# A change to a kernel

A Trainium2 kernel in raw Bass. Each change is traced through the code before it is run; then its result is given, and at the end why.

## The inputs

From the reference program:

~~~python
D_MODEL = 1024
BATCH = 1
SEQ = 512
DEPTH = 1
DEC_BATCH = 8
DEC_SEQ = 8
PAST_LEN = 4096
PAGE_SIZE = 128
N_META = 16
NORM_EPS = 1e-6
CONV_A_DIM = D_MODEL
CONV_A_W = 3
SSD_INNER = 2 * D_MODEL
SSD_HEADDIM = 64
SSD_HEADS = SSD_INNER // SSD_HEADDIM
SSD_STATE = 128
SSD_GROUPS = 4
SSD_HPG = SSD_HEADS // SSD_GROUPS
SSD_CONV_W = 4
SSD_CONV_DIM = SSD_INNER + 2 * SSD_GROUPS * SSD_STATE
SSD_CHUNK = 128
IN_DIM = 3 * CONV_A_DIM + SSD_INNER + SSD_CONV_DIM + SSD_HEADS + 2 * D_MODEL
PEER_HEADS = 8
N_KEYS = 128
N_EXPERTS = N_KEYS * N_KEYS
PEER_TOPK = 16
PEER_QDIM = 256
PEER_HALF = PEER_QDIM // 2
PEER_BLOCK = 256
kernel_name = 'hybrid_shortconv_ssd_peer_step'
_drawn_inputs = setup_inputs
def setup_inputs(seed: int = 0) -> dict:
    key = jax.random.key(seed)
    ks = jax.random.split(key, 32)
    f32 = jnp.float32
    nrm = lambda k, shape, scale: jax.random.normal(k, shape, f32) * scale
    dt_init = jnp.exp(jax.random.uniform(ks[10], (DEPTH, SSD_HEADS), f32, math.log(1e-3), math.log(1e-1)))
    return {
        'x_prompt': nrm(ks[0], (BATCH, SEQ, D_MODEL), 1.0),
        'x_sample': nrm(ks[1], (DEC_BATCH, DEC_SEQ, D_MODEL), 1.0),
        'state_conv_a': nrm(ks[2], (DEPTH, DEC_BATCH, CONV_A_W - 1, CONV_A_DIM), 1.0),
        'state_conv_ssd': nrm(ks[3], (DEPTH, DEC_BATCH, SSD_CONV_W - 1, SSD_CONV_DIM), 1.0),
        'state_ssm': nrm(ks[4], (DEPTH, DEC_BATCH, SSD_HEADS, SSD_HEADDIM, SSD_STATE), 0.1),
        'meta_tokens': nrm(ks[5], (N_META, D_MODEL), 1.0),
        'norm_mix_w': 1.0 + nrm(ks[6], (DEPTH, D_MODEL), 0.02),
        'w_in': nrm(ks[7], (DEPTH, D_MODEL, IN_DIM), D_MODEL ** -0.5),
        'conv_a_w': nrm(ks[8], (DEPTH, CONV_A_W, CONV_A_DIM), CONV_A_W ** -0.5),
        'w_a_out': nrm(ks[9], (DEPTH, CONV_A_DIM, D_MODEL), CONV_A_DIM ** -0.5),
        'ssd_conv_w': nrm(ks[11], (DEPTH, SSD_CONV_W, SSD_CONV_DIM), SSD_CONV_W ** -0.5),
        'ssd_conv_b': nrm(ks[12], (DEPTH, SSD_CONV_DIM), 0.01),
        'ssd_dt_bias': dt_init + jnp.log(-jnp.expm1(-dt_init)),
        'ssd_a_log': jnp.log(jax.random.uniform(ks[13], (DEPTH, SSD_HEADS), f32, 1.0, 16.0)),
        'ssd_d': 1.0 + nrm(ks[14], (DEPTH, SSD_HEADS), 0.1),
        'ssd_norm_w': 1.0 + nrm(ks[15], (DEPTH, SSD_INNER), 0.02),
        'w_ssd_out': nrm(ks[16], (DEPTH, SSD_INNER, D_MODEL), SSD_INNER ** -0.5),
        'w_o': nrm(ks[17], (DEPTH, D_MODEL, D_MODEL), D_MODEL ** -0.5),
        'norm_ffn_w': 1.0 + nrm(ks[18], (DEPTH, D_MODEL), 0.02),
        'peer_w_q': nrm(ks[19], (DEPTH, D_MODEL, PEER_HEADS * PEER_QDIM), D_MODEL ** -0.5),
        'peer_sub_keys': nrm(ks[20], (DEPTH, PEER_HEADS, 2, N_KEYS, PEER_HALF), PEER_HALF ** -0.5),
        'peer_u': nrm(ks[21], (DEPTH, N_EXPERTS, D_MODEL), D_MODEL ** -0.5),
        'peer_v': nrm(ks[22], (DEPTH, N_EXPERTS, D_MODEL), PEER_HEADS ** -0.5),
        'norm_final_w': 1.0 + nrm(ks[23], (D_MODEL,), 0.02),
    }
def setup_inputs(seed=0):
    import zlib
    import numpy as np
    out = dict(_drawn_inputs(seed))
    spreads = {}
    factors = {'ssd_conv_b': 3.666, 'ssd_norm_w': 8.775, 'norm_final_w': 24.361, 'norm_ffn_w': 12.853}
    for name, (base, spread) in spreads.items():
        noise = np.random.default_rng([zlib.crc32(name.encode()), seed]).standard_normal(out[name].shape)
        drawn = base * np.exp(spread * noise) if base else spread * noise
        out[name] = __import__('jax').numpy.asarray(drawn.astype(out[name].dtype))
    for name, factor in factors.items():
        out[name] = (out[name] * factor).astype(out[name].dtype)
    return out
~~~

## The kernel

This version passes the check below. Parts that the changes do not touch are left out, as marked.

~~~python
from contextlib import ExitStack
import concourse.bass as bass
from concourse import mybir
ALU = mybir.AluOpType
ACT = mybir.ActivationFunctionType
AX = mybir.AxisListType
F32 = mybir.dt.float32
F32R = mybir.dt.float32r
BF16 = mybir.dt.bfloat16
F16 = mybir.dt.float16
U32 = mybir.dt.uint32
P = 128
D = 1024
KT = D // P
N_META, SEQ = 16, 512
# ... lines 16 to 18 left out
T = TP + TS
HF = T // 2
HP = TP - HF
TK = T - N_META
HK = TK // 2
EPS = 1e-6
HEADS, HEADDIM, STATE = 32, 64, 128
GROUPS, HPG = 4, 8
GW = HPG * HEADDIM
XT = 2 * D // P
CT = XT + 2 * GROUPS
HA, HS = 2, 3
C0 = N_META - 2 * HA
HC = (T - C0) // 2
LA = HA + TP + DEC_B * (HA + DEC_L)
LS = HS + TP + DEC_B * (HS + DEC_L)
CHUNKS = [(0, N_META)] + [(N_META + P * c, P) for c in range(SEQ // P)] + [(TP, TS)]
NC = len(CHUNKS)
# ... lines 37 to 42 stand in the diff
T_ROWS, T_HALF = TK - P, TK - P - HALF
TT = [(T_ROWS, PH)] + [(t, PH) for t in range(0, T_HALF, P)] + [(T_HALF, PH // 2)]
assert T_HALF % P == 0 and T_HALF <= ND
TB = 16
TW_ = TB // 2
NB = ND // TB
SB = 2 * TB
GI = 8
NG = NKEYS // GI
LOWEST = -3.0e38
# ... lines 53 to 59 stand in the diff
UB = [(b + 1) * (TAIL - 1 - M_LEAD) // NB - b * (TAIL - 1 - M_LEAD) // NB for b in range(NB)]
M_BLOCK = [M_LEAD + sum(UB[:b]) for b in range(NB + 1)]
M_GATE = M_BLOCK[-1]
# ... lines 63 to 65 left out
assert sum(UG_FIRST) == UG
UG_ALL = 9
M_RING = M_TILE[3] + 9
PICK_LAG = 4
ROW_LAG = 3
N_PICK = PH * TOPK
N_ROW = N_PICK + N_PICK // SPREAD
DOTS_T = [0, 26, 26, 26, 12]
# ... lines 74 to 82 left out
RECTS = [(0, 1, 16), (1, 4, 8), (4, 8, 4), (8, TOPK, 2)]
PLACES = [sum((b - a) * w for a, b, w in RECTS[:r]) for r in range(len(RECTS) + 1)]
N_CAND = PLACES[-1]
assert all((i + 1) * (w + 1) > TOPK for a, b, w in RECTS for i in range(a, b))
assert all(w == TOPK >> r and PLACES[r] % w == 0 for r, (a, b, w) in enumerate(RECTS))
SEARCH = 6 * 2 * PH * (NKEYS + 192) + 6 * PH * (N_CAND + 192) + 1400 + 2 * 6400
N_DT, N_XBC, N_A, N_Z, N_GB, N_GA, N_AO, N_SO, N_WO, N_WQ = 1, CT, 3 * KT, XT, KT, KT, KT, 2 * KT, KT, 2 * KT
# ... lines 90 to 94 left out
Q_RAW = 4
XR = -(-T // P)
# ... lines 97 to 125 left out
    after = DOTS_U + DOTS_V
    d0 = N_PICK + sum(after[:u + 1])
    return range(d0, d0 + after[u + 1])
def sums_of(i):
    return range(max(i - I_SUM, 0) * N_ROW // (NKEYS - I_SUM), max(i - I_SUM + 1, 0) * N_ROW // (NKEYS - I_SUM))
def rows_in_order():
    use = [(k, M_TILE[j] + (i + 1) * UT[j] // (n + 1))
           for j, n in enumerate(DOTS_T) for i, k in enumerate(range(sum(DOTS_T[:j]), sum(DOTS_T[:j + 1])))]
    use += [(k, M_BLOCK[b] + UB[b]) for b in range(NB) for k in dots_of(b)]
    use += [(k, TAIL + (k - N_PICK) * 2 * GI // (N_ROW - N_PICK)) for k in range(N_PICK, N_ROW)]
# ... lines 136 to 142 stand in the diff
def slot_of(j):
    if j < J_RING:
        return j % UG
# ... lines 146 to 158 left out
def trunk(nc, xT, x_rows, units, keys, cols, heads, hist_a, hist_s, ssm_in, rows_u, rows_v,
# ... lines 160 to 165 left out
    with ExitStack() as ctx:
        def at(name, off, shape, dt=F32):
# ... lines 168 to 172 left out
        def sem(name):
            return ctx.enter_context(nc.semaphore(name))
# ... lines 175 to 193 left out
        iota = const("iota", [P, P])
# ... lines 195 to 205 left out
        R_HT = pos[0]
        R_RING = R_HT + 2 * KT * TW
        R_XS = R_RING + (RAW + 4) * 4 * D
# ... lines 209 to 246 left out
        rows = [at(f"rows{i}", R1 + i * 4 * D, [P, D]) for i in range(XR - 1)]
# ... lines 248 to 268 left out
        qu = at("qu", R_MA, [P, Q_RAW, TK])
        sgb = at("sgb", R_X, [P, KT, TK])
        n_hi = at("n_hi", R_XS, [P, XT, T], F32R)
        zb = [at(f"zb{i}", R_X + 4 * i * TW, [P, 4, TK]) for i in range(2)]
        n_lo = at("n_lo", R_HT, [P, XT, T], F32R)
        sqg = [at(f"sqg{i}", R_HT + (XT - 2 + i) * TW, [P, TK]) for i in range(2)]
        mt = [at(f"mt{i}", R_TMP + i * TW, [P, TK]) for i in range(2)]
        q = at("q", R_XS, [P, 2 * PH, TK])
# ... lines 277 to 296 stand in the diff
        assert max(tpos[0], R1 + 2 * GI * ND * 4) <= R_UG and R_UG + 5 * 4 * D <= R_X
        late, lpos = stack(A_HIST)
        e_hi0 = late("e_hi0", [P, D], F32R)
        dots = late("dots", [P, N_ROW])
        eid = late("eid", [P, N_ROW], U32)
        coef = at("coef", R_HT + 2 * KT * 4 * TK, [P, N_ROW])
        pick0 = at("pick0", R_XS + 2 * KT * 4 * TK, [P, N_ROW])
        assert 8 * KT * TK + 4 * N_ROW <= 2 * KT * TW
# ... lines 305 to 330 left out
        ps = ctx.enter_context(nc.psum_tensor("ps", [P, 8, 512], F32))
# ... lines 332 to 356 left out
        s_unit = sem("unit_used")
# ... lines 358 to 369 left out
        s_qs = sem("queries_scaled")
# ... lines 371 to 384 left out
        s_h = sem("normed_split")
# ... lines 386 to 427 left out
        s_q = sem("queries_ready")
        s_key = sem("keys_loaded")
        s_sc = sem("scores_ready")
        s_scs = sem("scores_copied")
        s_be = sem("softmax_shifted")
        s_bx = sem("softmax_exp")
        s_pk = sem("picks_ready")
        s_pkT = sem("picks_turned")
# ... lines 436 to 445 left out
        s_scf = sem("scores_read")
        s_ehi = sem("expert_weights_hi")
        s_gp = sem("sample_columns_ready")
        s_hr = sem("sample_rows_ready")
        s_eid = sem("expert_ids_ready")
# ... lines 451 to 491 left out
        def _(sp_):
            sp_.dma_start(col[:], cols).then_inc(s_col, 16)
# ... lines 494 to 497 left out
            for i in range(XR):
                sp_.dma_start(rows[i][:], x_rows[:, i]).then_inc(s_xt[i], 16)
            sp_.dma_start(raw[:, 2, :], units[2]).then_inc(ld[2], 16)
            sp_.dma_start(hd[:, 0:2], heads).then_inc(s_in, 16)
# ... lines 502 to 531 left out
        def _(pool):
            chain = [0]
            def link(ins):
                chain[0] += 1
                ins.then_inc(s_pc, 1)
                pool.wait_ge(s_pc, chain[0])
# ... lines 538 to 557 left out
            def split_unit(r, s, landed, used, hi_done):
# ... lines 559 to 561 left out
                pool.sem_inc(s_wbeg, 1)
# ... lines 563 to 571 left out
            for n in range(U_PEER // RAW * RAW, U_PEER):
                split_unit(n % RAW, n % 2, 16 * (n // RAW + 1), n - 1, n + 1)
            def gather(j):
# ... lines 575 to 584 stand in the diff
                    in_offset=bass.IndirectOffsetOnAxis(ap=eid[:, k:k + 1], axis=0)).then_inc(s_ug[SLOT[j]], 16)
            for m in range(2 * NKEYS):
                n = U_PEER + m
                pool.wait_ge(s_ehi, m + 1)
# ... lines 589 to 596 stand in the diff
        def _(pe):
            mm = pe.matmul
            def unit(n, L, mov_hi, mov_lo, k0=0, start=True, stop=True, slot=None, par=None,
# ... lines 600 to 604 left out
                t0 = 0 if all_tokens or mov_hi.shape[2] == TK else N_META
                if n is not None and n in PARKED[N_PRE:N_A]:
                    a, w_, t0 = accc[par], HC, C0
# ... lines 608 to 679 left out
            for n in range(N_RAW, U_PARK + 1):
# ... lines 681 to 687 left out
                if 0 <= c < NC:
                    t0, w = CHUNKS[c]
# ... lines 690 to 697 left out
            for c, (t0, n) in enumerate(CHUNKS):
                sample = c == NC - 1
                for g in range(GROUPS):
# ... lines 701 to 705 left out
                    if ys < 0:
# ... lines 707 to 717 left out
                        mm(S3, bT[0:n, :], xde[0:n, :], start=True, stop=True).then_inc(s_st, 1)
# ... lines 719 to 765 left out
                    if not sample:
                        mm(S3, bT[0:n, :], xde[0:n, :], start=True, stop=True).then_inc(s_st, 1)
# ... lines 768 to 815 left out
            for k in range(KT):
                if k == 6:
                    added_squares(1 + GROUPS)
                elif k == 7:
# ... lines 820 to 822 left out
            part(U_WQ + 1, 0, 4, gu, L + 1)
            spread_out(1 + GROUPS)
            part(U_WQ + 1, 4, KT, gu, L + 1)
# ... lines 826 to 835 stand in the diff
                pe.wait_ge(s_w, U_PEER + 1 + m)
                pe.wait_ge(s_accf[par], half)
                hi, lo = e_hi[c], w_lo[:, (U_PEER + c) % 2, :]
                for k in range(KT):
                    if parts:
                        pe.wait_ge(parts, k + 1)
                    for i, (w, x_) in enumerate(((hi, mov[0]), (hi, mov[1]), (lo, mov[0]))):
                        last = mm(accp[par], w[:, k * P:(k + 1) * P], x_[:, k, t0:t0 + ND],
# ... lines 844 to 847 left out
            def scores(j):
                t0, heads = TT[j]
                for i in range(2 * PH):
                    r, p0, n = i, 0, P
                    if heads < PH:
                        r, p0, n = i % (2 * heads), i // (2 * heads) * HALF, HALF
                    last = mm(ps[p0:p0 + n, 4 + r // 4, r % 4 * P:(r % 4 + 1) * P], q[:, i, t0:t0 + n],
                              key_sb[:, i, :], start=True, stop=True)
                last.then_inc(s_sc, 1)
            def turn_rows(i, columns, out):
                pe.wait_ge(s_gp, i + 1)
                for k in range(KT):
# ... lines 860 to 866 stand in the diff
                    for p_ in parts:
                        n = p_.stop - p_.start
# ... lines 869 to 882 stand in the diff
                    activations(m)
            def gates(b, par, first):
                pe.wait_ge(s_oh, b + 1)
# ... lines 886 to 939 left out
        def _(act):
            chain = [0]
            def link(ins):
                chain[0] += 1
                ins.then_inc(s_ac, 1)
                act.wait_ge(s_ac, chain[0])
# ... lines 946 to 961 left out
            def hi_parts(r, out, ks=(0, KT)):
                for k in range(*ks):
                    act.wait_ge(s_hf, r * KT + k + 1)
                    act.activation(halves(out[:, k, :]), normed_rows(r, k, out.shape[2]), ACT.Copy).then_inc(s_hhi, 1)
            def unscaled_hi(w, k, out):
                act.activation(out[:, k, :], x[:, k, T - out.shape[2]:], ACT.Copy, scale=c_(w, k)).then_inc(s_uhi, 1)
# ... lines 968 to 991 left out
            for i in range(XR):
                act.wait_ge(s_xt[i], 16)
                act.activation(rows[i][:], rows[i][:], ACT.Square, accum_out=ss0[:, i:i + 1]).then_inc(s_us, 1)
            act.wait_ge(s_unit, 1)
            act.activation(halves(sp[0][:]), acc[0][0:HEADS], ACT.Copy).then_inc(s_accf[0], 1)
# ... lines 997 to 1011 left out
            act.activation(pk[2], pk[1], ACT.Exp, scale=-1.0).then_inc(s_spe, 1)
            act.activation(hd[:, 2:3], hd[:, 1:2], ACT.Exp).then_inc(s_spe, 1)
# ... lines 1014 to 1022 left out
            for j in range(CT + 1):
                if j < CT:
# ... lines 1025 to 1033 left out
                    act.activation(ps_[2][1], ps_[2][0], ACT.Copy).then_inc(s_accf[n % 2], 1)
# ... lines 1035 to 1037 left out
                if j == 0:
                    act.wait_ge(s_sp, 1)
                    act.activation(dq[64:96, :], dq[0:32, :], ACT.Exp).then_inc(s_de, 1)
                    first, rest = to_end(0, T_END), to_end(T_END, T - T_END)
                    act.activation(first, first, ACT.Exp)
                    act.activation(rest, rest, ACT.Exp).then_inc(s_de, 1)
# ... lines 1044 to 1054 left out
                if 0 <= c < NC:
# ... lines 1056 to 1059 left out
                    act.activation(dqT[0:w, c, :], S0[0:w, 0:P], ACT.Copy).then_inc(s_dTs, 1)
# ... lines 1061 to 1077 left out
            for c, (t0, n) in enumerate(CHUNKS):
                sample = c == NC - 1
                for g in range(GROUPS):
# ... lines 1081 to 1088 left out
                    act.activation(seg[0:n, :, 0:n], seg[0:n, :, 0:n], ACT.Exp, scale=-1.0).then_inc(s_exp, 1)
# ... lines 1090 to 1140 left out
            for i in range(KT):
                act.wait_ge(s_vf, i + 1)
                act.activation(kept(v_hi[:, i, :]), kept(v_f), ACT.Copy).then_inc(s_vhi, 1)
# ... lines 1144 to 1170 left out
            for g in range(GROUPS):
                for j in range(4 * g, 4 * g + 4):
                    act.wait_ge(s_nf, j + 1)
                    act.activation(kept(n_hi[:, j, :]), hf[j % 2][:, 0:TK], ACT.Copy).then_inc(s_nhi, 1)
# ... lines 1175 to 1178 left out
            for j in range(KT):
                act.wait_ge(s_mf, j + 1)
                act.activation(m_hi[:, j, :], ma[:, j, :], ACT.Copy).then_inc(s_mhi, 1)
# ... lines 1182 to 1186 left out
            def query_copy(j, out):
                L = U_WQ - L_SHIFT + j
                act.wait_ge(s_unit, U_WQ + j + 1)
                return act.activation(halves(out), acck[L % 2], ACT.Copy)
            def unscaled_query(j):
# ... lines 1192 to 1197 stand in the diff
            unscaled_query(1)
            hi_parts(1, g_hi, (2, 6))
# ... lines 1200 to 1217 stand in the diff
                if j >= N_WQ - HS_:
                    expert_hi(j - (N_WQ - HS_))
            L0 = U_PEER - L_SHIFT
# ... lines 1221 to 1232 left out
                    .then_inc(s_as[b], 16)
            def activated(m):
                gelu(m, m // 2, m % 2, m < 2)
# ... lines 1236 to 1244 stand in the diff
                act.wait_ge(s_pkT, j)
                n = min(P, ND - TT[j][0])
                here = slice(TT[j][0], TT[j][0] + n)
                blocks = slice(TT[j][0] // TB, (TT[j][0] + n) // TB)
                turned_picks = S0[:, 0:3 * P].rearrange("p (a t) -> p a t", a=3)[:, :, 0:n]
                act.activation(keyb[:, blocks].rearrange("p b i t -> p i b t"),
                               turned_picks[:, 0:2].rearrange("p i (b t) -> p i b t", t=TB), ACT.Copy)
# ... lines 1252 to 1268 stand in the diff
                B, part_ = b // 2, b % 2
                act.wait_ge(s_gm, b + 1)
                if B >= 2 and part_ == 0:
                    act.wait_ge(s_gs[pair_half(B)], 16 * GQ * (B // 2))
                act.activation(gt[:, pair_half(B), :, part_ * TB:(part_ + 1) * TB],
                               ps[:, 4:8, :].rearrange("p a (t i) -> p i (a t)", i=P),
                               ACT.Copy, scale=1.0 / PART).then_inc(s_gt, 1)
# ... lines 1276 to 1292 left out
            act.wait_ge(s_hr, 2)
# ... lines 1294 to 1300 left out
            def act_part(g, u, first=False):
# ... lines 1302 to 1307 left out
                act.activation(prod[u % 2], abuf[:, u // 4, u % 4, :], ACT.Copy).then_inc(s_ap, 1)
            def hi_part(g, u, par):
                act.wait_ge(s_pm, g * GI + u + 1)
                act.activation(p_hi[par][:, u, :], prod[u % 2], ACT.Copy).then_inc(s_phi, 1)
            for u in range(GI):
                gelu(TAIL + u, (TAIL + u) // 2, u % 2)
                if u == 0:
                    act.wait_ge(s_gt, NB)
                    for hb in range(2):
                        act.activation(gbuf[:, hb, NB // 2 - 1], gt[:, 1, hb * (GI // 2):(hb + 1) * (GI // 2), :],
                                       ACT.Copy).then_inc(s_gc, 1)
                expert_hi(TAIL + u + HS_)
                if u == 3:
                    act.wait_ge(s_ud, N_PICK)
# ... lines 1322 to 1355 left out
            act.activation(dots[:], dots[:], ACT.Gelu).then_inc(s_act, 1)
# ... lines 1357 to 1362 left out
            act.activation(osb[:].rearrange("p (a t) -> p a t", a=2), acc_rows, ACT.Copy).then_inc(s_osb, 1)
# ... lines 1364 to 1381 left out
        def _(dve):
            chain = [0]
            def link(ins):
                chain[0] += 1
                ins.then_inc(s_dc, 1)
                dve.wait_ge(s_dc, chain[0])
            tt_, ts_, stt = dve.tensor_tensor, dve.tensor_scalar, dve.scalar_tensor_tensor
# ... lines 1389 to 1400 left out
            def rsqrt(r, scale):
# ... lines 1402 to 1404 left out
                ts_(v, turned[0:nq], scale, EPS, ALU.mult, ALU.add).then_inc(s_vt, 1)
                inverse_root(r, v, i, w)
                diagonals(nq, NT, i).then_inc(s_diag, 1)
            def normed(r, w, out_lo, out_hi, beside=None):
                n = out_lo.shape[2]
                for k in range(KT + 1):
                    if k < KT:
                        if k >= 2:
                            dve.wait_ge(s_h, r * KT + k - 1)
                        stt(normed_rows(r, k, n), halves(x[:, k, T - n:]), c_(w, k), inv[:, :, 0:n // 2],
                            ALU.mult, ALU.mult).then_inc(s_hf, 1)
                    if k:
# ... lines 1417 to 1419 left out
                        tt_(halves(out_lo[:, i, :]), normed_rows(r, i, n), halves(out_hi[:, i, :].bitcast(F32)),
                            ALU.subtract).then_inc(s_h, 1)
# ... lines 1422 to 1434 left out
            ts_(v, ss0, 1.0 / D, EPS, ALU.mult, ALU.add).then_inc(s_vt, 1)
# ... lines 1436 to 1483 left out
            tt_(sample_view(to_end(TP, TS)), cs[:, :, DEC_L - 1:DEC_L].to_broadcast([HEADS, DEC_B, DEC_L]), cs,
                ALU.subtract).then_inc(s_sp, 1)
            def decay_tables():
# ... lines 1487 to 1498 left out
                dve.sem_inc(s_ds, 1)
# ... lines 1500 to 1514 left out
            def head_rows(s):
                t0, n = CHUNKS[s // GROUPS]
                h0 = s % GROUPS * HPG
# ... lines 1518 to 1524 left out
            for c, (t0, n) in enumerate(CHUNKS):
                sample = c == NC - 1
                mask = smask[:].rearrange("p b r -> p (b r)") if sample else causal[0:n, 0:n]
                for g in range(GROUPS):
# ... lines 1529 to 1561 left out
                    tt_(wT[0:n, :, 0:n], seg[0:n, :, 0:n],
                        cbm[0:n, 0:n].unsqueeze(1).to_broadcast([n, HPG, n]), ALU.mult).then_inc(s_wT, 1)
# ... lines 1564 to 1566 left out
                    if sample:
# ... lines 1568 to 1570 left out
                        tt_(ysb[0:n, :], ysb[0:n, :], S1[0:n, :], ALU.add).then_inc(s_ysb, 1)
# ... lines 1572 to 1578 left out
                    else:
# ... lines 1580 to 1586 left out
                        tt_(xg, xg, S2.rearrange("p (j q) -> p j q", j=4), ALU.add).then_inc(s_y2, 1)
# ... lines 1588 to 1591 left out
                        tt_(st, st, S3, ALU.add).then_inc(s_state, 1)
                    if sample:
# ... lines 1594 to 1598 left out
                        for q_ in range(4):
                            pq = prev[:, (2 * g + q_ // 2) % 3, q_ % 2::2, :]
                            dve.wait_ge(s_sst, 4 * g + q_ + 1)
                            tt_(pq, pq, pair_banks[q_ % 2], ALU.add).then_inc(s_snew, 1)
                        dve.wait_ge(s_snew, 4 * (g + 1))
                        dve.sem_inc(s_state, 1)
            dve.wait_ge(s_y2, (NC - 1) * GROUPS)
            def v_low(i):
                dve.wait_ge(s_vhi, i + 1)
                tt_(kept(v_lo[:, i, :]), kept(v_f), kept(v_hi[:, i, :]).bitcast(F32), ALU.subtract).then_inc(s_v, 1)
# ... lines 1609 to 1611 left out
            for i in range(KT):
# ... lines 1613 to 1616 left out
                C, X, B = (cxb[cxb_of(i)][:, a, :] for a in range(3))
                dve.wait_ge(s_cxb[cxb_of(i)], 16 * ((i + 1) // 2) if i else 16)
                tt_(line_a[:, W0:HA + TP], C[:, C0:TP], X[:, C0:TP], ALU.mult)
                tt_(sample_view(line_a[:, HA + TP:])[:, :, HA:], sample_view(C[:, TP:]),
                    sample_view(X[:, TP:]), ALU.mult).then_inc(s_la, 1)
# ... lines 1622 to 1644 left out
            def group_add(g, j):
# ... lines 1646 to 1649 left out
                tt_(a, a, ssp[:, :, 0:HK], ALU.add).then_inc(s_sga, 1)
# ... lines 1651 to 1665 left out
            for g in range(GROUPS):
                dve.wait_ge(s_inv, 2 + g)
                for j in range(4 * g, 4 * g + 5):
# ... lines 1669 to 1675 left out
                    if j > 4 * g:
                        i = j - 1
                        dve.wait_ge(s_nhi, i + 1)
                        tt_(kept(n_lo[:, i, :]), hf[i % 2][:, 0:TK], kept(n_hi[:, i, :]).bitcast(F32),
                            ALU.subtract).then_inc(s_n, 1)
# ... lines 1681 to 1683 left out
            for j in range(KT):
# ... lines 1685 to 1689 left out
                dve.sem_inc(s_accf[L % 2], 1)
                tt_(ma[:, j, :], ma[:, j, :], mt[j % 2][:], ALU.add).then_inc(s_mf, 1)
                dve.wait_ge(s_mhi, j + 1)
                tt_(m_lo[:, j, :], ma[:, j, :], m_hi[:, j, :].bitcast(F32), ALU.subtract).then_inc(s_m, 1)
            dve.wait_ge(s_xr, 16)
            def add_squares(r, k):
                dve.wait_ge(s_sq, XT + KT * (r - GROUPS - 1) + k + 1)
                if k == 1:
                    tt_(sqa[:, 0:TK], squares_of(XT), squares_of(XT + 1), ALU.add).then_inc(s_sqa, 1)
                else:
                    dve.wait_ge(s_sqa, (KT - 2) * (r - GROUPS - 1) + k - 1)
                    tt_(sqa[:, 0:TK], sqa[:, 0:TK], squares_of(XT + k), ALU.add).then_inc(s_sqa, 1)
            for j in range(KT):
# ... lines 1703 to 1706 left out
                dve.sem_inc(s_accf[L % 2], 1)
                dve.sem_inc(s_x1, 1)
# ... lines 1709 to 1714 left out
            dve.wait_ge(s_inv, 2 + GROUPS)
            normed(1, "ffn", g_lo, g_hi)
            dve.wait_ge(s_unit, U_WQ + Q_RAW)
# ... lines 1718 to 1724 stand in the diff
            tt_(g_sum[:], *sample_cols, ALU.add).then_inc(s_gp, 1)
            dve.wait_ge(s_out, 48)
            def top16(vals, idx, src, rows, cols, step):
                for i in range(rows):
                    last = dve.max(vals[:, i, 0:8], src[:, i, :])
                    step(cols)
                link(last)
                for i in range(rows):
                    dve.max_index(idx[:, i, 0:8], vals[:, i, 0:8], src[:, i, :])
                    last = dve.match_replace(src[:, i, :], vals[:, i, 0:8], src[:, i, :], LOWEST)
                    step(3 * cols)
                link(last)
                for i in range(rows):
                    last = dve.max(vals[:, i, 8:16], src[:, i, :])
                    step(cols)
                link(last)
                for i in range(rows):
                    last = dve.max_index(idx[:, i, 8:16], vals[:, i, 8:16], src[:, i, :])
                    step(cols)
                link(last)
# ... lines 1745 to 1748 left out
            def row_dot(k):
                rows = row_landed(k)
                dve.tensor_tensor_reduce(rows, rows, h_rows if k < N_PICK else h_spread, 1.0, 0.0, ALU.mult, ALU.add, dots[:, k:k + 1])\
                    .then_inc(s_ud, 1)
            def row_sum(k):
                rows = row_landed(N_ROW + k)
                a = acc_rows if k < N_PICK else acc_spread
                if k % N_PICK:
                    dve.wait_ge(s_ud, PLACE[N_ROW + k])
                    stt(a, rows, coef[:, k:k + 1], a, ALU.mult, ALU.add).then_inc(s_ud, 1)
                else:
                    ts_(a, rows, coef[:, k:k + 1], None, ALU.mult).then_inc(s_ud, 1)
            def one_hots(b, par, due=()):
                if b >= 2:
                    dve.wait_ge(s_gm, b - 1)
                shape = [P, 2, TW_, P, 2]
                across = iota2[:].unsqueeze(1).to_broadcast([P, 2 * TW_, P, 2])
                keys_ = keyb[:, b].rearrange("p i (a c) -> p (i a) c", c=2).unsqueeze(2)\
# ... lines 1767 to 1769 left out
                tt_(oh[:, par, 1:3].rearrange("p i a k c -> p (i a) k c"), across, keys_, ALU.is_equal).then_inc(s_eq, 1)
                for k in due[0:1]:
                    row_dot(k)
                dve.wait_ge(s_eq, b + 1)
                tt_(oh[:, par, 0:2], plain, weights, ALU.mult).then_inc(s_oh, 1)
                for k in due[1:]:
                    row_dot(k)
            def parted_weights(j):
                dve.wait_ge(s_pks, j)
                here = slice(TT[j][0], min(TT[j][0] + P, ND))
# ... lines 1780 to 1798 stand in the diff
                               pair[:, :, 0, a:b].unsqueeze(3).to_broadcast(rect),
                               pair[:, :, 1, 0:w].unsqueeze(2).to_broadcast(rect), ALU.add)
                link(last)
                step(1400 * heads // 8)
                top16(best, besti[:].rearrange("p (h k) -> p h k", h=PH), cand, heads, N_CAND + 192, step)
# ... lines 1804 to 1814 stand in the diff
                link(ts_(lev, place, PLACES[1], None, ALU.is_ge))
                link(stt(lev, place, PLACES[2], lev, ALU.is_ge, ALU.add))
                link(stt(lev, place, PLACES[3], lev, ALU.is_ge, ALU.add))
                link(tt_(lev, widest[:].to_broadcast([P, np_]), lev, ALU.logical_shift_right))
                link(tt_(colm, place, lev, ALU.bitwise_and))
# ... lines 1820 to 1852 stand in the diff
                        own0, pick_0 = i * NX // HALF * HALF + HALF - NX, i * NX % HALF
                        own, here = slice(own0, own0 + NX), slice(pick_0, pick_0 + N_ROW - N_PICK)
                        dve.tensor_copy(pick0[to, N_PICK:], pick[own, 2, here])
                        last = stt(coef[to, N_PICK:], pick[own, 0, here], float(NKEYS), pick[own, 1, here],
                                   ALU.mult, ALU.add)
                    link(last)
                    dve.tensor_copy(eid[:, N_PICK:], coef[:, N_PICK:]).then_inc(s_eid, 1)
                    spread_cols = (a[:, :, ND:T_ROWS].bitcast(F32).unsqueeze(2).to_broadcast([P, KT, SPREAD, NX])
                                   for a in (g_hi, g_lo))
                    tt_(g_spread[:], *spread_cols, ALU.add).then_inc(s_gp, 1)
# ... lines 1863 to 1874 left out
            dve.wait_ge(s_hr, 2)
# ... lines 1876 to 1879 left out
            def add_tile(g, u):
                p_ = (L0 + u) % 2
                dve.wait_ge(s_unit, g * KT + (U_PEER + NKEYS + u + 1))
                xu = x[:, u, N_META:N_META + ND]
                tt_(xu, xu, accp[p_], ALU.add).then_inc(s_x2, 1)
                dve.wait_ge(s_x2, g * KT + u + 1)
                dve.sem_inc(s_accf[p_], 1)
# ... lines 1887 to 1934 left out
            for u in range(KT):
                if u == 2:
                    dve.wait_ge(s_ot, 1)
                    for xk, turned_out in ((x[:, :, T - P:], turned_rows), (x[:, :, T - NS:T - P], turned_spread)):
                        tt_(xk, xk, turned_out, ALU.add).then_inc(s_xs, 1)
# ... lines 1940 to 1950 left out
def inputs_of(x_prompt, x_sample, state_conv_a, state_conv_ssd, state_ssm, meta_tokens, norm_mix_w, w_in,
# ... lines 1952 to 1954 left out
    A = lambda a: np.asarray(a)
# ... lines 1956 to 1981 left out
    keys = np.ascontiguousarray(A(peer_sub_keys)[0].transpose(3, 0, 1, 2).reshape(P, 2 * PH, NKEYS))
    colp = lambda a: A(a).reshape(-1, P).T
    cols = np.ascontiguousarray(np.concatenate([
# ... lines 1985 to 1988 left out
    heads = np.ascontiguousarray(np.tile(np.stack([A(ssd_dt_bias)[0], A(ssd_a_log)[0]], 1), (P // HEADS, 1)))
# ... lines 1990 to 2021 left out
~~~

## The check

Each version is built for the chip and then run in the instruction-level simulator with its race detector on. The run must end, and the outputs must be finite and agree with the reference within bounds. A version can fail by a data race, a semaphore race, a deadlock, NaN or inf, wrong values, a read of memory that it has not written, or a refusal by the build. The simulator fills memory that was never written with NaN and refuses most reads of bytes that still belong to an earlier tile.

## Change 1, to the kernel above

~~~diff
--- before.py
+++ after.py
@@ -37,6 +37,8 @@
 PH, NKEYS, TOPK = 8, 128, 16
 HALF = P // 2
 SPREAD = 4
+PAIR = 2
+PARTS = PH // PAIR
 NX = P // SPREAD
 NS = P + NX
 ND = TK - NS
@@ -53,7 +55,7 @@
 NT = 8
 NQ = T // NT
 TAIL = NKEYS - GI
-UT = [12, 18, 19, 19, 9]
+UT = [4, 20, 20, 20, 10]
 M_TILE = [sum(UT[:j]) for j in range(len(UT) + 1)]
 M_TOP = M_TILE[-1]
 M_LEAD = M_TOP + 2
@@ -136,7 +138,7 @@
     return use + [(N_ROW + k, TAIL + i) for i in range(I_SUM, NKEYS) for k in sums_of(i)]
 ROWS = rows_in_order()
 PLACE = {k: j for j, (k, _) in enumerate(ROWS)}
-M_FIRST = UT[0] + 1
+M_FIRST = 2
 def used_until(j):
     return max(ROWS[j][1] + ROW_LAG, M_FIRST + len(UG_FIRST))
 J_RING = UG + sum(used_until(j) < M_RING for j in range(N_ROW))
@@ -277,20 +279,19 @@
         tk, tpos = stack(R1)
         sc = tk("sc", [P, 2 * PH, NKEYS])
         cand = at("cand", tpos[0], [P, PH, N_CAND])
-        eq = tk("eq", [P, PH, TOPK * TOPK], BF16)
+        eq = tk("eq", [P, 2 * PH, TOPK * TOPK], BF16)
         key_sb = tk("key_sb", [P, 2 * PH, NKEYS])
         top = tk("top", [P, 2 * PH, TOPK])
         topi = tk("topi", [P, 2 * PH, TOPK], U32)
         topf = tk("topf", [P, 2 * PH, TOPK], BF16)
-        keyd = tk("keyd", [P, PH, TOPK], BF16)
+        keyd = tk("keyd", [P, 2 * PH, TOPK], BF16)
         best = tk("best", [P, PH, TOPK])
         besti = tk("besti", [P, PH * TOPK], U32)
         level = tk("level", [P, PH * TOPK], U32)
         widest = tk("widest", [P, 1], U32)
         column = tk("column", [P, PH * TOPK], U32)
         bself = tk("bself", [P, 2, PH * TOPK], BF16)
-        steps = tk("steps", [P, TOPK], BF16)
-        starts = tk("starts", [P, TOPK], BF16)
+        marks = tk("marks", [P, 2, TOPK], BF16)
         sm = tk("sm", [P, 2, PH])
         pick = tk("pick", [P, 3, PH * TOPK])
         R_UG = R1 + 2 * 4 * NKEYS * SB
@@ -575,10 +576,12 @@
                 if row_before(j) is not None:
                     pool.wait_ge(s_ud, row_before(j) + 1)
                 elif j == J_RING:
-                    pool.wait_ge(s_sc, len(TT))
+                    pool.wait_ge(s_sc, PARTS - 1 + len(TT))
                 k = ROWS[j][0]
-                if k == N_PICK:
-                    pool.wait_ge(s_eid, 2)
+                if k < N_PICK and k % (PAIR * TOPK) == 0:
+                    pool.wait_ge(s_eid, k // (PAIR * TOPK) + 1)
+                elif k == N_PICK:
+                    pool.wait_ge(s_eid, PARTS + 1)
                 table, k = (rows_u, k) if k < N_ROW else (rows_v, k - N_ROW)
                 pool.indirect_dma_start(
                     out=ug[SLOT[j]][:], out_offset=None, in_=table,
@@ -589,8 +592,8 @@
                 pool.wait_ge(s_unit, n - 1)
                 pool.tensor_tensor(w_lo[:, n % 2, :], raw[:, n % RAW, :], e_hi[m % HS_].bitcast(F32), ALU.subtract)\
                     .then_inc(s_w, 1)
-                if m == UT[0] + 1:
-                    pool.wait_ge(s_eid, 1)
+                if m == M_FIRST:
+                    pool.wait_ge(s_hr, 1)
                 for j in gathers_after(m):
                     gather(j)
         @block.tensor
@@ -826,10 +829,20 @@
             for j in range(2, Q_RAW):
                 tile(U_WQ + j, L + j, *gu)
             as_ready(U_WQ + Q_RAW, L + Q_RAW, (g_hi, g_lo), s_h, KT)
+            def first_scores(c):
+                if c == 0:
+                    pe.wait_ge(s_key, 16)
+                    pe.wait_ge(s_qs, Q_RAW)
+                else:
+                    pe.wait_ge(s_q, 4 * c + 4 - Q_RAW)
+                for i in range(4 * c, 4 * c + 4):
+                    last = mm(ps[:, 4 + c, i % 4 * P:(i % 4 + 1) * P], q[:, i, T_ROWS:TK], key_sb[:, i, :],
+                              start=True, stop=True)
+                last.then_inc(s_sc, 1)
             for j in range(Q_RAW + 1, N_WQ):
+                if j % 4 == 1:
+                    first_scores(j // 4 - 1)
                 tile(U_WQ + j, L + j, g_hi, g_lo)
-            pe.wait_ge(s_q, N_WQ)
-            pe.wait_ge(s_key, 16)
             L0 = U_PEER - L_SHIFT
             def expert_unit(m, c, half, mov, t0, parts=None):
                 par = (L0 + c) % 2
@@ -860,7 +873,7 @@
                     last = pe.transpose(out[:, k // 4, k % 4 * P:(k % 4 + 1) * P], columns[:, k], ident[:])
                 last.then_inc(s_hr, 1)
             def picks(j):
-                pe.wait_ge(s_scs, min(j + 2, len(TT)))
+                pe.wait_ge(s_scs, PARTS - 1 + min(j + 2, len(TT)))
                 pe.wait_ge(s_pk, j + 1)
                 parts = [slice(0, P)] if TT[j][1] == PH else [slice(0, HALF), slice(HALF, P)]
                 for i in range(3):
@@ -869,14 +882,15 @@
                         to = (1, 0, 2)[i] * P
                         last = mm(S0[p_, to:to + n], pick[p_, i, 0:n], ident[p_, p_], start=True, stop=True)
                 last.then_inc(s_pkT, 1)
+            pe.wait_ge(s_q, N_WQ - Q_RAW)
             turn_rows(0, g_sum[:], h_rows)
-            scores(0)
+            first_scores(PARTS - 1)
             for j in range(len(TT)):
                 for m in range(M_TILE[j], M_TILE[j + 1]):
                     if m == M_TILE[j] + PICK_LAG and j > 1:
                         picks(j - 1)
-                    if m == M_TILE[j] + PICK_LAG + 2 and j + 1 < len(TT):
-                        pe.wait_ge(s_scs, j + 1)
+                    if m == M_TILE[j] + (PICK_LAG + 2 if j else 2) and j + 1 < len(TT):
+                        pe.wait_ge(s_scs, PARTS + j)
                         if j > 1:
                             pe.wait_ge(s_pks, j - 1)
                         scores(j + 1)
@@ -1192,6 +1206,7 @@
                 query_copy(j, qu[:, j, :]).then_inc(s_qu, 1)
                 act.wait_ge(s_qu, j + 1)
                 act.sem_inc(s_accf[(U_WQ - L_SHIFT + j) % 2], 1)
+            act.dma_start(key_sb[:], keys).then_inc(s_key, 16)
             deviation(1 + GROUPS)
             unscaled_query(0)
             hi_parts(1, g_hi, (0, 2))
@@ -1200,18 +1215,27 @@
             unscaled_query(2)
             hi_parts(1, g_hi, (6, KT))
             unscaled_query(3)
-            act.wait_ge(s_h, 2 * KT)
-            act.dma_start(key_sb[:], keys).then_inc(s_key, 16)
             def expert_hi(m, i=None, quads=1):
                 n = U_PEER + m
                 step = 0 if i is None else i * (4 * quads)
                 act.wait_ge(ld[n % RAW], 16 * (n // RAW + 1) + (step * 4 if i is not None else 0))
                 act.wait_ge(s_unit, n - HS_ + 1 + step)
                 act.activation(e_hi[m % HS_], raw[:, n % RAW, :], ACT.Copy).then_inc(s_ehi, 1)
+            def first_scores_out(c):
+                act.wait_ge(s_sc, c + 1)
+                act.activation(sc[:, 4 * c:4 * c + 4].rearrange("p a k -> p (a k)"), ps[:, 4 + c, :],
+                               ACT.Copy).then_inc(s_scs, 1)
+            def first_exp(c):
+                act.wait_ge(s_be, c + 1)
+                act.activation(best[:, 0:PAIR], best[:, 0:PAIR], ACT.Exp).then_inc(s_bx, 1)
             for j in range(Q_RAW, N_WQ):
                 link(query_copy(j, q[:, j, :]))
                 act.sem_inc(s_accf[(U_WQ - L_SHIFT + j) % 2], 1)
                 act.sem_inc(s_q, 1)
+                if j % 4 == 0:
+                    first_scores_out(j // 4 - 1)
+                elif j % 4 == 2:
+                    first_exp(j // 4 - 1)
                 if j == N_WQ - HS_:
                     act.wait_ge(s_out, 48)
                     act.wait_ge(s_qs, Q_RAW)
@@ -1236,9 +1260,8 @@
                 expert_hi(m + HS_)
             def scores_out(j):
                 nb = TT[j][1] // 2
-                act.wait_ge(s_sc, j + 1)
-                if j:
-                    act.wait_ge(s_scf, j)
+                act.wait_ge(s_sc, PARTS + j)
+                act.wait_ge(s_scf, j)
                 act.activation(sc[:, 0:4 * nb].rearrange("p (a b) k -> p a (b k)", a=nb), ps[:, 4:4 + nb, :],
                                ACT.Copy).then_inc(s_scs, 1)
             def picks_out(j):
@@ -1252,17 +1275,19 @@
                 act.activation(partb[:, blocks, 0], turned_picks[:, 2].rearrange("p (b t) -> p b t", t=TB),
                                ACT.Copy, scale=PART)
                 act.activation(wrest[:, here], turned_picks[:, 2], ACT.Copy, scale=PART).then_inc(s_pks, 1)
-            scores_out(0)
+            first_scores_out(PARTS - 1)
             for j in range(len(TT)):
                 m0, n = M_TILE[j], UT[j]
                 heads = TT[j][1]
                 for m in range(m0, m0 + n):
                     if m == m0 + PICK_LAG and j > 1:
                         picks_out(j - 1)
-                    if m == m0 + n // 2 + 2 and j + 1 < len(TT):
+                    if j == 0 and m == n - 1:
+                        first_exp(PARTS - 1)
+                    if m == m0 + (n // 2 + 2 if j else n - 1) and j + 1 < len(TT):
                         scores_out(j + 1)
-                    if m == m0 + 3 * n // 4 + 1:
-                        act.wait_ge(s_be, j + 1)
+                    if j and m == m0 + 3 * n // 4 + 1:
+                        act.wait_ge(s_be, PARTS + j)
                         act.activation(best[:, 0:heads], best[:, 0:heads], ACT.Exp).then_inc(s_bx, 1)
                     activated(m)
             def gates_out(b):
@@ -1718,7 +1743,6 @@
             for j in range(Q_RAW):
                 dve.wait_ge(s_qu, j + 1)
                 link(tt_(halves(q[:, j, :]), halves(qu[:, j, :]), inv[:, :, 0:HK], ALU.mult))
-                dve.sem_inc(s_q, 1)
                 dve.sem_inc(s_qs, 1)
             sample_cols = (g_hi[:, :, T_ROWS:].bitcast(F32), g_lo[:, :, T_ROWS:].bitcast(F32))
             dve.wait_ge(s_h, 2 * KT)
@@ -1780,19 +1804,14 @@
                 blocks = slice(here.start // TB, here.stop // TB)
                 rest = wrest[:, here].rearrange("p (b t) -> p b t", t=TB)
                 link(tt_(partb[:, blocks, 1], rest, partb[:, blocks, 0], ALU.subtract))
-            for j, (t0, heads) in enumerate(TT):
+            def search(scored, h0, heads, step, turned_before=0):
                 rows, np_ = 2 * heads, heads * TOPK
-                due = [*range(sum(DOTS_T[:j]), sum(DOTS_T[:j + 1]))]
-                passed = [0]
-                def step(cols):
-                    passed[0] += cols * 8 // heads
-                    if due and passed[0] * (DOTS_T[j] + 1) >= SEARCH * (DOTS_T[j] - len(due) + 1):
-                        row_dot(due.pop(0))
-                dve.wait_ge(s_scs, j + 1)
-                top16(top, topi, sc, rows, NKEYS + 192, step)
-                dve.sem_inc(s_scf, 1)
+                picked = slice(h0 * TOPK, h0 * TOPK + np_)
+                dve.wait_ge(s_scs, scored)
+                top16(top, topi, sc[:, 2 * h0:], rows, NKEYS + 192, step)
+                if h0 + heads == PH or heads == PH // 2:
+                    dve.sem_inc(s_scf, 1)
                 pair = top[:, 0:rows].rearrange("p (h i) k -> p h i k", i=2)
-                shape = [P, heads, TOPK, TOPK]
                 for r, (a, b, w) in enumerate(RECTS):
                     rect = [P, heads, b - a, w]
                     last = tt_(cand[:, 0:heads, PLACES[r]:PLACES[r + 1]].rearrange("p h (i j) -> p h i j", j=w),
@@ -1804,11 +1823,11 @@
                 link(dve.tensor_reduce(sm[:, 0, 0:heads], best[:, 0:heads, 0:1], AX.X, ALU.max))
                 tt_(best[:, 0:heads], best[:, 0:heads], sm[:, 0, 0:heads].unsqueeze(2).to_broadcast([P, heads, TOPK]),
                     ALU.subtract).then_inc(s_be, 1)
-                if j == 0:
-                    dve.tensor_copy(steps[:], iota[:, 0:TOPK])
-                    dve.memset(starts[:, 0:1], 0.0)
+                if scored == 1:
+                    dve.tensor_copy(marks[:, 1], iota[:, 0:TOPK])
+                    dve.memset(marks[:, 0, 0:1], 0.0)
                     for r, (a, b, w) in enumerate(RECTS[1:]):
-                        ts_(starts[:, a:b], iota[:, a:b], float(w), float(PLACES[r + 1] - a * w), ALU.mult, ALU.add)
+                        ts_(marks[:, 0, a:b], iota[:, a:b], float(w), float(PLACES[r + 1] - a * w), ALU.mult, ALU.add)
                     ts_(widest[:], iota_i[:, 0:1], 0, TOPK - 1, ALU.mult, ALU.add)
                     dve.tensor_copy(iota2[:], iota[:].unsqueeze(2).to_broadcast([P, P, 2]))
                 place, lev, colm = (a[:, 0:np_] for a in (besti, level, column))
@@ -1820,33 +1839,45 @@
                 dve.tensor_reduce(bself[:, 0, 0:np_], place.unsqueeze(2), AX.X, ALU.max)
                 dve.tensor_reduce(bself[:, 1, 0:np_], colm.unsqueeze(2), AX.X, ALU.max)
                 link(dve.tensor_copy(topf[:, 0:rows], topi[:, 0:rows]))
-                keyf = topf[:, 0:rows].rearrange("p (h i) k -> p h i k", i=2)
-                dve.tensor_copy(keyd[:, 0:heads, 0:1], keyf[:, :, 0, 0:1])
-                link(tt_(keyd[:, 0:heads, 1:], keyf[:, :, 0, 1:], keyf[:, :, 0, 0:TOPK - 1], ALU.subtract))
-                if j > 1:
-                    dve.wait_ge(s_pkT, j - 1)
-                e3 = eq[:, 0:heads].rearrange("p h (k j) -> p (h k) j", j=TOPK)
-                e4 = eq[:, 0:heads].rearrange("p h (k j) -> p h k j", j=TOPK)
-                look = ((starts, ALU.is_ge, keyd[:, 0:heads]), (steps, ALU.is_equal, keyf[:, :, 1, :]))
-                for i, (marks, meets, key) in enumerate(look):
-                    link(tt_(e3, bself[:, i, 0:np_].unsqueeze(2).to_broadcast([P, np_, TOPK]),
-                             marks[:].unsqueeze(1).to_broadcast([P, np_, TOPK]), meets))
-                    link(tt_(e4, e4, key.unsqueeze(2).to_broadcast(shape), ALU.mult))
-                    step(4096 * heads // 8)
-                    link(dve.tensor_reduce(pick[:, i, 0:np_], e3, AX.X, ALU.add))
-                    step(2304 * heads // 8)
-                dve.wait_ge(s_bx, j + 1)
+                keyf = topf[:, 0:rows].rearrange("p (h i) k -> p i h k", i=2)
+                keys_ = keyd[:, 0:rows].rearrange("p (i h) k -> p i h k", i=2)
+                dve.tensor_copy(keys_[:, :, :, 0:1], keyf[:, :, :, 0:1])
+                link(tt_(keys_[:, :, :, 1:], keyf[:, :, :, 1:], keyf[:, :, :, 0:TOPK - 1], ALU.subtract))
+                met = eq[:, 0:rows].rearrange("p (i h) (k j) -> p i (h k) j", i=2, j=TOPK)
+                shape = [P, 2, np_, TOPK]
+                link(tt_(met, bself[:, :, 0:np_].unsqueeze(3).to_broadcast(shape),
+                         marks[:].unsqueeze(2).to_broadcast(shape), ALU.is_ge))
+                weighed = eq[:, 0:rows].rearrange("p r (k j) -> p r k j", j=TOPK)
+                link(tt_(weighed, weighed, keyd[:, 0:rows].unsqueeze(2).to_broadcast([P, rows, TOPK, TOPK]), ALU.mult))
+                step(8192 * heads // 8)
+                if turned_before:
+                    dve.wait_ge(s_pkT, turned_before)
+                link(dve.tensor_reduce(pick[:, 0:2, picked], met, AX.X, ALU.add))
+                step(4608 * heads // 8)
+                dve.wait_ge(s_bx, scored)
                 link(dve.tensor_reduce(sm[:, 0, 0:heads], best[:, 0:heads], AX.X, ALU.add))
                 link(dve.reciprocal(sm[:, 1, 0:heads], sm[:, 0, 0:heads]))
-                link(tt_(pick[:, 2, 0:np_].rearrange("p (h k) -> p h k", h=heads), best[:, 0:heads],
+                link(tt_(pick[:, 2, picked].rearrange("p (h k) -> p h k", h=heads), best[:, 0:heads],
                          sm[:, 1, 0:heads].unsqueeze(2).to_broadcast([P, heads, TOPK]), ALU.mult))
+            for c in range(PARTS):
+                search(c + 1, c * PAIR, PAIR, lambda cols: None)
+                here = slice(c * PAIR * TOPK, (c + 1) * PAIR * TOPK)
+                dve.tensor_copy(pick0[:, here], pick[:, 2, here])
+                link(stt(dots[:, here], pick[:, 0, here], float(NKEYS), pick[:, 1, here], ALU.mult, ALU.add))
+                dve.tensor_copy(eid[:, here], dots[:, here]).then_inc(s_eid, 1)
+            dve.sem_inc(s_pk, 1)
+            dve.wait_ge(s_hr, 1)
+            dve.wait_ge(s_eid, PARTS)
+            for j, (t0, heads) in enumerate(TT[1:], 1):
+                np_ = heads * TOPK
+                due = [*range(sum(DOTS_T[:j]), sum(DOTS_T[:j + 1]))]
+                passed = [0]
+                def step(cols):
+                    passed[0] += cols * 8 // heads
+                    if due and passed[0] * (DOTS_T[j] + 1) >= SEARCH * (DOTS_T[j] - len(due) + 1):
+                        row_dot(due.pop(0))
+                search(PARTS + j, 0, heads, step, j - 1)
                 dve.sem_inc(s_pk, 1)
-                if j == 0:
-                    dve.tensor_copy(pick0[:, 0:np_], pick[:, 2, 0:np_])
-                    link(stt(coef[:, 0:np_], pick[:, 0, 0:np_], float(NKEYS), pick[:, 1, 0:np_], ALU.mult, ALU.add))
-                    dve.tensor_copy(eid[:, 0:np_], coef[:, 0:np_]).then_inc(s_eid, 1)
-                    dve.wait_ge(s_hr, 1)
-                    dve.wait_ge(s_eid, 1)
                 if heads < PH:
                     for i in range(SPREAD):
                         to = slice(i * NX, (i + 1) * NX)
~~~

### Trace

1. The diff in order:
- Constants: `PAIR`=2, `PARTS`=4. `UT` becomes [4,20,20,20,10], `M_FIRST` becomes 2.
- `tk` stack: `eq` and `keyd` double, `marks` replaces `steps` and `starts`, `key_sb` moves.
- Pool: the `s_sc`, `s_eid` and `s_hr` waits around `gather`.
- PE: `first_scores(c)` goes into the query loop (bank 4+c); waits on `s_scs` and `s_q` change.
- ACT: the `key_sb` DMA is issued earlier; `first_scores_out` and `first_exp` are added; `scores_out` is re-indexed.
- DVE: `search` is a function run on four head pairs, then on tiles 1 to 4; lookups are merged; `dots` is scratch for ids; `s_q` loses its DVE increment.

2. Space. `R_UG` = R1+2·4·128·32 = R1+32768. `sc` 8192, `eq` 16·256·2 = 8192, `key_sb` 8192 give 24576. `top` and `topi` add 2048, `topf` and `keyd` 1024, `best`, `besti`, `level`, `column`, `bself` 2560, `marks` 64, `sm` 64, `pick` 1536, `widest` 4 (perhaps padded). The total is near 31.9 KB, under 32768, so the `tpos[0]` side of the assert holds. `cand` (8·72·4 = 2304 B) still overlays `eq` only.

3. Score order on PE. N_WQ=16, Q_RAW=4. `j % 4 == 1` at j=5, 9, 13 gives c=0, 1, 2. c=0 waits `s_qs` 4 (queries 0..3). c=1 waits `s_q` 4; ACT alone now increments, from j=4, so 4 means queries 4..7. c=2 waits 8, c=3 waits 12 = all. ACT reaches j=8, copies query 8 and then waits `s_sc` 2. PE issues tile 8 before `first_scores(1)`, which needs only query 7. No cycle.

4. PSUM. Does bank 4+c still hold something read by DVE? The DVE reads of `inv` (wherever it sits) in `normed(1, …)` and in the query scaling precede `dve.sem_inc(s_qs, 1)`, each scaling behind `link`. PE waits `s_qs` 4 before bank 4, and later parts follow in order. ACT reads bank 4+c while PE next writes 5+c, so banks differ. `scores(1)` at m=2 waits `s_scs` PARTS+0 = 4, so all four banks have been read.

5. Counts after the first tile. `s_sc` and `s_scs`: 4 from the parts, then 5..8. `scores_out(1)` waits `s_sc` 5. `picks(1)` waits `s_scs` 3+3 = 6, which is `scores_out(2)`. `picks(4)` waits 8. `J_RING` waits 4-1+5 = 8, the last `scores`, issued at m=44+6=50 before M_RING=44+9=53. `s_be` and `s_bx`: 4, then PARTS+j. `s_pk`: one after the parts, then one per tile, so `picks(j)` waiting j+1 matches. `s_scf`: c=3 gives 6+2=8, one increment; the parts before it give none; tiles with 8 heads or 4 give one each.

6. Can ACT block at `first_exp(3)`? At m=3 ACT waits `s_be` 4. DVE needs `s_scs` 4, given before the tile loop, and `s_bx` 3, from j=14. `scores_out(1)` then needs `s_scf` 1, already passed by search 3. Pool at m=2 waits `s_hr` 1 after its own split, and row 0 waits `s_eid` 1, produced by search 0. Row 96 would need `s_eid` 4, but the four tiles use 90 rows, so the early gathers stay below it. The ring-size lines are left out; no cycle shows.

7. Paced dots. Steps now total 8192+4608 = 12800, matching `2 * 6400`. One row is popped per step, with spacing 57592/27 = 2133. At 44792 there are 20 pops; then two more give 22 of 26. Are four lost? The earlier code, with four such steps, reached only 24, so a drain of `due` must follow, in lines left out (1863 to 1874). It would take four as well as two.

8. Lookup arithmetic. `keyd` holds key differences for both i. Sum over j of (value ≥ mark_j)·difference_j telescopes to the key at the selected place. `marks[:, 0]` are the row starts, `marks[:, 1]` are 0..15, so the column lookup is also right. Differences up to 127 are exact in bf16. `eq` rows are (i h), and `weighed` and `keyd` use the same row order. `(h k)` merges: h step 256 = 16·16. The output `pick[:, 0:2, picked]` is [P,2,np_]. Each operand has at most three free dims.

9. Hazards between searches. The ends of the reads of `best`, `top`, `cand`, `eq` and `sm` are linked before the next search writes. The Trainium skill's Vector engine page says the pipeline drain does not make a same-engine read after write safe; the `link` waits before each dependent read supply the semaphore. `sc[:, 4c:4c+4]` is disjoint from part c+1, which ACT may be writing. From tile 2, `pick` waits `s_pkT` j-1 before both writes. The marks writes precede several links.

10. `dots` as scratch. Columns are written per pair, linked, then copied to `eid` with `s_eid`. `row_dot` begins only after `dve.wait_ge(s_eid, PARTS)`. The bytes at `A_HIST` are shared with `e_hi0`, which ACT writes after `s_out` 48; DVE has waited the same count. `pick0` begins at R_XS+2·KT·4·TK, just past `q`, and its first write follows the DVE wait `s_unit` U_WQ+Q_RAW.

11. The `key_sb` DMA. It loses `act.wait_ge(s_h, 2 * KT)` and is issued before `deviation(1 + GROUPS)`, into R1+16384..24576; formerly R1+12288..20480. `rows[0..3]` end at R1+16384, exactly below. Which buffer last held those bytes in the normalisation phase is left out. Likewise the first `sc` write now comes before ACT's own `s_out` 48, though after `s_qs` 4 through `s_sc`. The printed waits fit `s_out` guarding `A_HIST`, and no printed buffer conflicts.

12. Weighing. Counts, lookups and orders agree throughout, with no certain fault on the printed lines. The riskiest access is the early `key_sb` load, where a race with an unseen tenant of R1 would be the first failure; the move above the end of `rows[3]` clears it of the printed tenant. The new bank 4 writes are closed by `pe.wait_ge(s_qs, Q_RAW)`. The forecast is a pass with moderate confidence.

Verdict before the run: it passes the check (chance of passing: 66 in 100).

### Result

The version passed the check. It also gave the right result on a Trainium2 chip.

## Why change 1 passed

A near version failed with a data race:

~~~text
PsumBankConflict: PSUM bank conflict (core 0): PE WRITE(ps) and the earlier Activation READ(ps) both use PSUM bank 2, partitions 0-31, and nothing orders them: the earlier instruction is Activation instruction #530 and engine PE is only synchronized with Activation instructions through #528.
Prior Instruction I-16359 : ACT Activation wait:S[unit_used]>=128 out=[dt.float32@q_141_set+8064:[[9216, 128], [1, 576]]] in=[dt.float32@ps_set+1024:[[4096, 128], [512, 2], [1, 288]], 0, 1, 0] func=ActivationFunctionType.Copy  update:S[scalar_chain]++1
[cut]
~~~

From that version to this one:

~~~diff
--- before.py
+++ after.py
@@ -883,4 +883,5 @@
                         last = mm(S0[p_, to:to + n], pick[p_, i, 0:n], ident[p_, p_], start=True, stop=True)
                 last.then_inc(s_pkT, 1)
+            pe.wait_ge(s_q, N_WQ - Q_RAW)
             turn_rows(0, g_sum[:], h_rows)
             first_scores(PARTS - 1)
@@ -1804,5 +1805,5 @@
                 rest = wrest[:, here].rearrange("p (b t) -> p b t", t=TB)
                 link(tt_(partb[:, blocks, 1], rest, partb[:, blocks, 0], ALU.subtract))
-            def search(scored, h0, heads, step):
+            def search(scored, h0, heads, step, turned_before=0):
                 rows, np_ = 2 * heads, heads * TOPK
                 picked = slice(h0 * TOPK, h0 * TOPK + np_)
@@ -1850,4 +1851,6 @@
                 link(tt_(weighed, weighed, keyd[:, 0:rows].unsqueeze(2).to_broadcast([P, rows, TOPK, TOPK]), ALU.mult))
                 step(8192 * heads // 8)
+                if turned_before:
+                    dve.wait_ge(s_pkT, turned_before)
                 link(dve.tensor_reduce(pick[:, 0:2, picked], met, AX.X, ALU.add))
                 step(4608 * heads // 8)
@@ -1874,7 +1877,5 @@
                     if due and passed[0] * (DOTS_T[j] + 1) >= SEARCH * (DOTS_T[j] - len(due) + 1):
                         row_dot(due.pop(0))
-                if j > 1:
-                    dve.wait_ge(s_pkT, j - 1)
-                search(PARTS + j, 0, heads, step)
+                search(PARTS + j, 0, heads, step, j - 1)
                 dve.sem_inc(s_pk, 1)
                 if heads < PH:
~~~

The change drops `pe.wait_ge(s_q, N_WQ)`, which stood before `turn_rows(0, g_sum[:], h_rows)`. That wait also kept PE off the PSUM banks that Activation still reads in `query_copy`. With DVE's `dve.sem_inc(s_q, 1)` gone, only Activation raises `s_q`, once for each query from `Q_RAW` to 15, each after `link`. Full count is therefore 16 - 4 = 12, and the new `pe.wait_ge(s_q, N_WQ - Q_RAW)` waits for the last of them.

The near version lacks that line. `first_scores(PARTS - 1)` also waits for 12, but only after `turn_rows`. Its message shows the read: the input at `ps_set+1024` begins at bank 1024/512 = 2 and spans two banks, and the output at 8064 = 14 · 576 is query 14. The PE writer is not named; `turn_rows` is the likely one, since it is the printed write between the place of the missing wait and that of the next one, and the bank of `h_rows` is on left-out lines.

The rule comes from the message and the Trainium skill's PSUM page: two engines on one bank and quadrant must be ordered. The moved `s_pkT` wait does not touch this pair.

The trace in hindsight. The forecast was right, but the deciding risk was not closed. Step 4 examined only banks 4 + c, and no step asked what orders `turn_rows` after the query copies in bank 2; `pe.wait_ge(s_q, N_WQ - Q_RAW)` does. Step 3's counts 4, 8 and 12 hold. Step 12, "The riskiest access is the early `key_sb` load", is false: the near run broke in PSUM bank 2. Step 10, "shared with `e_hi0`", is false on the printed order: `late` places `dots` after `e_hi0`, not over it. Steps 6, 7 and 11 rested partly on left-out lines: the gather schedule, the drain of `due`, and the earlier tenant of the `key_sb` bytes. The clean run shows no fault from these in the simulator.

To carry over. When a change removes or splits a semaphore wait ahead of several instructions, list every later write on that engine which the wait also ordered, PSUM banks included, and recount the full value if an incrementing engine was removed.
